# A change to a kernel

A Trainium2 kernel in raw Bass. Each change is traced through the code before it is run; then its result is given, and at the end why.

## The inputs

From the reference program:

~~~python
D_MODEL = 1024
BATCH = 1
SEQ = 256
DEPTH = 2
HEAD_DIM = 64
N_HEADS = D_MODEL // HEAD_DIM
D_FF = 4 * D_MODEL
DECAY_LORA = 64
AAA_LORA = 64
GATE_LORA = 160
N_SHIFT_MIX = 6
BLOCK_Q = 128
N_A_LAYERS = DEPTH // 2
N_B_LAYERS = DEPTH - N_A_LAYERS
NORM_EPS = 1e-6
GN_EPS = 64e-5
N_MIXERS = 2
NEG = -1e30
D_FF_2 = 4 * D_MODEL
RET_HEADS = 4
RET_DK = D_MODEL // RET_HEADS
RET_DV = 2 * RET_DK
RET_CHUNK = 128
RET_THETA = 10000.0
RET_IN = 2 * RET_HEADS * RET_DK + 2 * RET_HEADS * RET_DV
MOBA_HEADS = 8
MOBA_DH = D_MODEL // MOBA_HEADS
MOBA_BLOCK = 256
MOBA_TOPK = 3
MOBA_QCHUNK = 8
ROPE_THETA = 500000.0
ROPE_DIM = MOBA_DH // 4
MOBA_IN = 3 * MOBA_HEADS * MOBA_DH
_drawn_inputs = setup_inputs
def setup_inputs(seed=0):
    out = dict(first_inputs(seed))
    for name, value in second_inputs(seed + 1).items():
        if name != "x":
            out[name + "_2"] = value
    return out
def setup_inputs(seed=0):
    import zlib
    import numpy as np
    out = dict(_drawn_inputs(seed))
    spreads = {}
    factors = {'rwkv_w1': 8.0,
     'rwkv_w2': 8.0,
     'rwkv_a0': 2.977,
     'rwkv_a1': 3.052,
     'rwkv_a2': 3.171,
     'rwkv_k_k': 4.025,
     'rwkv_lnx_w': 2.787,
     'rwkv_lnx_b': 5.155,
     'kv_norm_g': 2.99,
     'k_norm_g': 5.84,
     'attn_norm_g': 5.918,
     'q_norm_g': 6.089,
     'ln_mlp_post_1_2': 2.787,
     'ln_mix_post_1_2': 2.904}
    for name, (base, spread) in spreads.items():
        noise = np.random.default_rng([zlib.crc32(name.encode()), seed]).standard_normal(out[name].shape)
        drawn = base * np.exp(spread * noise) if base else spread * noise
        out[name] = __import__('jax').numpy.asarray(drawn.astype(out[name].dtype))
    for name, factor in factors.items():
        out[name] = (out[name] * factor).astype(out[name].dtype)
    return out
~~~

## The kernel

This version passes the check below. Parts that the changes do not touch are left out, as marked.

~~~python
from contextlib import ExitStack
import numpy as np
import concourse.bass as bass
from concourse import mybir
F32 = mybir.dt.float32
F32R = mybir.dt.float32r
ACT = mybir.ActivationFunctionType
ALU = mybir.AluOpType
AXX = mybir.AxisListType.X
P = 128
D = 1024
T = 256
FF = 4096
MT = T // P
KT = D // P
RAW_RING, SPLIT_RING = 4, 2
# ... lines 17 to 22 stand in the diff
ROPE = 32
NORM_EPS, GN_EPS = 1e-6, 64e-5
NEG = -1e30
GEMMS = [("k", 8, 2), ("v", 8, 2), ("r", 8, 2), ("rwo", 8, 2), ("mlp0", 0, 0),
# ... lines 27 to 29 left out
READER = {"r": "act", "k": "act", "v": "act", "rwo": "sum", "fk": "act", "fv": "act", "fq": "act",
# ... lines 31 to 50 left out
U0, CHUNK0, READ_COUNT, UNITS = plan()
# ... lines 52 to 55 left out
TURNS = [("rwkv", "rwkv_norm_g", 8, True, 0), ("rwo", None, 8, False, 0), ("mlp0", "mlp_norm_g0", 8, True, 0),
# ... lines 57 to 74 left out
FEEDS = ("rwo", "mlp0", "kv", "attn", "mlp1", "ret", "mlp2", "moba", "mlp3")
def turn_bank(name, b):
    return (6, 7, 4, 5)[b] if name in FEEDS else 4 + b % 4
def constants():
    f = np.float32
    i = np.arange(P)
    c = {"ident": np.eye(P, dtype=f)}
# ... lines 82 to 94 stand in the diff
    c["head_spread"] = (i[:, None] == (32 * (h // 2 % 4) + 2 * (h // 8) + h % 2)[None, :]).astype(f)
    c["head_blocks"] = (i[:, None] // HD == i[None, :] // HD).astype(f)
    c["ones_row"] = np.ones((1, KT * T), f)
    causal = np.where(i[:, None] >= i[None, :], 0.0, NEG).astype(f)
    c["causal"] = np.concatenate([causal, np.zeros((P, P), f), causal], 1)
    h = np.arange(RET_H, dtype=f)
    lg = np.log(1.0 - 2.0 ** (-5.0 - h.astype(np.float64)))
    t = np.arange(T)
# ... lines 103 to 117 left out
CONST_KEEP = ["ident", "pair_masks", "scan_masks", "head_window", "head_blocks", "causal"]
def build(nc, a, out):
    with ExitStack() as ctx:
        def sb(name, shape, dt=F32):
            return ctx.enter_context(nc.sbuf_tensor(name, shape, dt))
        def sem(name):
            return ctx.enter_context(nc.semaphore(name))
# ... lines 125 to 131 left out
        keep = {n: sb(f"c_{n}", list(a[n].shape)) for n in CONST_KEEP if n != "causal"}
        ident = keep["ident"]
# ... lines 134 to 139 left out
        psum = [ctx.enter_context(nc.psum_tensor(f"bank{i}", [P, 512], F32)) for i in range(8)]
        def at(off, *dims):
            n = int(np.prod(dims))
            assert off + n <= NA, (off, dims)
            v = arena[:, off:off + n]
            names = "abcd"[:len(dims)]
            if len(dims) == 1:
                return v
            return v.rearrange(f"p ({' '.join(names)}) -> p {' '.join(names)}", **dict(zip(names, dims)))
# ... lines 149 to 160 left out
        bonus = small[:, 32:64]
# ... lines 162 to 177 left out
        E1, E2 = at(8240, KT * 2, LW), at(0, KT * 2, LW)
        kkT, sqT, rn = at(10496, KT, T), at(12544, KT, T), at(22784, T)
# ... lines 180 to 186 stand in the diff
        KB = at(9264, 4, P)
        KKSQ = at(14592, KT, T)
# ... lines 189 to 191 left out
        BONUS = raw[:, 2].rearrange("p k (a t) -> p (k a) t", a=2)
# ... lines 193 to 218 left out
        raw_landed = [sem(f"raw_landed{i}") for i in range(RAW_RING)]
        hi_done, lo_done, unit_used = sem("hi_done"), sem("lo_done"), sem("unit_used")
        acc_read = {"act": sem("acc_read_act"), "dve": sem("acc_read_dve")}
        spread_in = sem("spread_in")
        x_in = [sem(f"x_in{i}") for i in range(4)]
        ident_in, const_in, vecs_in, lora_in = sem("ident_in"), sem("const_in"), sem("vecs_in"), sem("lora_in")
        lnrow_in, fox_in, ret_in, moba_in = sem("lnrow_in"), sem("fox_in"), sem("ret_in"), sem("moba_in")
        post_in, out_done = sem("post_in"), sem("out_done")
        ss_done, ms_done, sd_done, rstd_done, xn_ready = (sem(n) for n in (
            "ss_done", "ms_done", "sd_done", "rstd_done", "xn_ready"))
        xn_act = sem("xn_act")
        turned, turned_hi, turned_lo, hT_ready = sem("turned"), sem("turned_hi"), sem("turned_lo"), sem("hT_ready")
        residual, eps_ready = sem("residual"), sem("eps_ready")
        row_ready, half_done = sem("row_ready"), sem("half_done")
        pss_done, pms_done, psd_done, ptmp_done = (sem(n) for n in (
            "pss_done", "pms_done", "psd_done", "ptmp_done"))
        up_done, up_low, up_sum, square_done, h_hi, h_lo = (sem(n) for n in (
            "up_done", "up_low", "up_sum", "square_done", "h_hi", "h_lo"))
        dve_step, pool_step = sem("dve_step"), sem("pool_step")
        first_mixed, first_hi, first_lo, mixed, mix_hi, mix_lo, lora1, lora1_act, lora2, lora2_read = (sem(n) for n in (
            "first_mixed", "first_hi", "first_lo", "mixed", "mix_hi", "mix_lo", "lora1", "lora1_act", "lora2", "lora2_read"))
        lw_ready, centred, exps_ready, sq_ready, sums_ready, sums_ms, sums_sd, rn_ready, rn_spread, spread_read = (
            sem(n) for n in ("lw_ready", "centred", "exps_ready", "sq_ready", "sums_ready", "sums_ms", "sums_sd",
                             "rn_ready", "rn_spread", "spread_read"))
        bonus_prod, bonus_sum, bonus_read, prepared, rho_ready, scale_ready = (sem(n) for n in (
            "bonus_prod", "bonus_sum", "bonus_read", "prepared", "rho_ready", "scale_ready"))
# ... lines 245 to 253 stand in the diff
                "keys_turned", "keys_ready", "state_prod", "state_ready"))
        kappa_ready, cleared = sem("kappa_ready"), sem("cleared")
        y_centred, y_squared, gn_ms, gn_sd, y_done, gate_ready = (sem(n) for n in (
            "y_centred", "y_squared", "gn_ms", "gn_sd", "y_done", "gate_ready"))
        wf_hi, wf_lo, f_prod, f_z, f_abs, f_ln, negc_ready, zeroed, bias_in = (sem(n) for n in (
            "wf_hi", "wf_lo", "f_prod", "f_z", "f_abs", "f_ln", "negc_ready", "zeroed", "bias_in"))
        logits, masked, maxed, expd, e_turned, pt_ready, av_prod, att_out = (sem(n) for n in (
            "logits", "masked", "maxed", "expd", "e_turned", "pt_ready", "av_prod", "att_out"))
        rope_swapped, rope_cos, roped = sem("rope_swapped"), sem("rope_cos"), sem("roped")
        rotated, scores, decayed, ret_prod, ret_ss, ret_ms, ret_sd, ret_out = (sem(n) for n in (
            "rotated", "scores", "decayed", "ret_prod", "ret_ss", "ret_ms", "ret_sd", "ret_out"))
        block = ctx.enter_context(nc.Block())
# ... lines 266 to 268 left out
        def _(sp):
# ... lines 270 to 278 left out
            sp.dma_start(ident[:, :], a["ident"]).then_inc(ident_in, 16)
# ... lines 280 to 285 left out
            for n in CONST_KEEP[1:-1]:
                sp.dma_start(keep[n][:, :], a[n]).then_inc(const_in, 16)
# ... lines 288 to 307 left out
        def _(act):
            done = [0]
            def hi_unit(u):
# ... lines 311 to 313 left out
                act.activation(whi[:, u % SPLIT_RING], raw[:, u % RAW_RING], ACT.Copy).then_inc(hi_done, 1)
# ... lines 315 to 331 left out
            def norm_first():
# ... lines 333 to 336 left out
                for f in range(2):
                    s = slice(f * UN, (f + 1) * UN)
                    act.activation(XN[:, 1, s], X[:, 1, s], ACT.Copy, scale=norm_rstd[:, 1:2]).then_inc(xn_act, 1)
            def fetch(func):
                act.activation(small[:, 0:1], eps_col, func)
            def turn_hi(name, banks=None):
                i = TI[name]
                _, g, kt, _, half = TURNS[i]
# ... lines 345 to 371 left out
            def by_token(dst, func=ACT.Copy):
                return lambda n, j, b: act.activation(dst[:, j, n * UN:(n + 1) * UN], b[:, :], func,
                                                      scale=norm_rstd[:, j:j + 1])
# ... lines 375 to 433 left out
            def attention(a0, heads, L, E, PT, name):
                for h in range(heads + 1):
                    if h < heads:
# ... lines 437 to 439 left out
                        for m in range(MT):
                            c0, c1 = (0, P) if m == 0 else (P, 3 * P)
# ... lines 442 to 447 left out
                    if h >= 1:
# ... lines 449 to 452 left out
                        act.activation(PT[:, g % 2], psum[2 + g % 2][:, 0:384], ACT.Copy).then_inc(pt_ready, 1)
# ... lines 454 to 463 left out
            for b in range(4):
# ... lines 465 to 467 left out
                act.activation(XH[:, 2 * b:2 * b + 2], XM[0][:, 2 * b:2 * b + 2], ACT.Copy).then_inc(first_hi, 1)
            def mix_to_hi(order, half):
                act.wait_ge(mixed, order)
                act.activation(XH[:, half * KT:(half + 1) * KT], XM[order % 2], ACT.Copy).then_inc(mix_hi, 1)
# ... lines 472 to 479 left out
            act.activation(ta[0:LORA, :], psum[5][0:LORA, 0:T], ACT.Copy).then_inc(lora1_act, 1)
# ... lines 481 to 485 left out
            for q, (dst, bias) in enumerate(((sT, "w0"), (aT, "a0"))):
# ... lines 487 to 492 left out
                if q == 0:
                    act.wait_ge(lora2_read, 4)
                    act.wait_ge(mix_lo, 2)
                    act.activation(lwT, sT, ACT.Copy, scale=-float(np.exp(-0.5))).then_inc(lw_ready, 1)
# ... lines 497 to 499 left out
            act.activation(E2, Lx, ACT.Exp, scale=-1.0).then_inc(exps_ready, 1)
# ... lines 501 to 504 left out
            for b in range(4):
                act.wait_ge(lora2, 8 + b + 1)
                act.activation(G[:, b // 2, (b % 2) * UN:(b % 2 + 1) * UN], psum[4 + b][:, :], ACT.Copy)\
# ... lines 508 to 512 left out
            def corner(c):
                for f in range(2):
# ... lines 515 to 520 stand in the diff
            def group_norm(r):
                act.wait_ge(y_centred, r + 1)
                act.activation(YQ, Y[:, r // 2, (r % 2) * UN:(r % 2 + 1) * UN], ACT.Square).then_inc(y_squared, 1)
                act.wait_ge(gn_ms, r + 1)
                act.activation(gn_var, gn_var, ACT.Sqrt).then_inc(gn_sd, 1)
# ... lines 526 to 545 stand in the diff
                    act.activation(SR[g % 2], psum[4][:, 0:256], ACT.Copy, scale=-1.0).then_inc(rhs_ready, 1)
                    if c == 0:
                        act.wait_ge(keys_turned, g + 1)
                        act.activation(KB, psum[6][:, :].rearrange("p (h s) -> p h s", h=4), ACT.Copy)\
                            .then_inc(keys_ready, 1)
                    act.wait_ge(sa_prod, G_ + 1)
                    act.activation(SA[g % 2], psum[4][:, 256:512], ACT.Copy).then_inc(sa_ready, 1)
                    if c and g == 3:
# ... lines 554 to 559 stand in the diff
            hi_upto(U0["rwo"] + 4 + 1)
            turn_hi("mlp0", (0, 1))
            hi_upto(U0["rwo"] + 4 + 2)
# ... lines 563 to 587 left out
            act.activation(WFH, wf.rearrange("p k n -> p (k n)"), ACT.Copy).then_inc(wf_hi, 1)
# ... lines 589 to 593 left out
            act.activation(fl[0:NH, :], fl[0:NH, :], ACT.Exp, scale=-1.0).then_inc(f_abs, 1)
            act.wait_ge(f_abs, 2)
            act.activation(fl[0:NH, :], fl[0:NH, :], ACT.Ln, bias=1.0).then_inc(f_ln, 1)
# ... lines 597 to 663 left out
        def _(dve):
            done = [0]
            steps = [0]
            def step(ins):
                steps[0] += 1
                ins.then_inc(dve_step, 1)
                dve.wait_ge(dve_step, steps[0])
# ... lines 671 to 674 left out
            def lo_upto(n):
                while done[0] < min(n, UNITS):
                    lo_unit(done[0])
                    done[0] += 1
# ... lines 679 to 704 left out
            def turn_lo(name, banks=None):
                i = TI[name]
                _, g, kt, _, half = TURNS[i]
# ... lines 708 to 815 left out
            def attention(a0, heads, scale, L, CAUSAL, dh, O, name):
                per = 512 // (MT * dh)
                for h in range(heads + 4):
                    if h < heads:
# ... lines 820 to 822 left out
                        dve.scalar_tensor_tensor(L[:, h % 2], psum[h % 2][:, 0:384], scale, CAUSAL,
                                                 ALU.mult, ALU.add).then_inc(masked, 1)
                        dve.wait_ge(masked, a0 + h + 1)
                        for m in range(MT):
                            c0, c1 = (0, P) if m == 0 else (P, 3 * P)
# ... lines 828 to 848 left out
            def mix_to_lo(j, order, half):
                dve.wait_ge(mix_hi, j)
                s = slice(half * KT, (half + 1) * KT)
                dve.tensor_tensor(XL[:, s], XM[order % 2], XH[:, s].bitcast(F32), ALU.subtract).then_inc(mix_lo, 1)
            def first_to_lo(b):
                dve.wait_ge(first_hi, b + 1)
                s = slice(2 * b, 2 * b + 2)
                dve.tensor_tensor(XL[:, s], XM[0][:, s], XH[:, s].bitcast(F32), ALU.subtract).then_inc(first_lo, 1)
# ... lines 857 to 895 left out
            dve.tensor_tensor(Lx, Lx, mids.broadcast_to((P, 2 * KT, LW)), ALU.subtract).then_inc(centred, 1)
# ... lines 897 to 908 left out
            dve.scalar_tensor_tensor(kT, sqT, 1.0, kT, ALU.add, ALU.mult).then_inc(prepared, 1)
# ... lines 910 to 920 left out
            b16 = BE.rearrange("p k (c t) -> p (k c) t", c=2)
            step(dve.tensor_tensor(aT, kkT, aT, ALU.mult))
            dve.tensor_tensor(b16, b16, E2[:, :, 1:LW], ALU.mult).then_inc(prepared, 1)
# ... lines 924 to 955 stand in the diff
                    dve.wait_ge(y_prod, G_ - 1)
                if c == 0 and g < 2:
                    dve.wait_ge(cleared, g + 1)
                for h in range(4):
                    dve.wait_ge(pair_prod, 4 * G_ + h + 1)
                    b = psum[h][:, 0:3 * P].rearrange("p (b t) -> p b t", b=3)
                    for rows, ts in ((slice(0, HD), slice(0, HD)), (slice(0, P), slice(HD, P))):
                        ins = dve.tensor_tensor(M2[g % 2][rows, h, :, ts], b[rows, :, ts], pm[rows, :, ts], ALU.mult)
                    ins.then_inc(pair_masked, 1)
            def state(g):
                dve.wait_ge(state_prod, g + 1)
                for pp in range(2):
                    p = 2 * g + pp
                    dve.scalar_tensor_tensor(S0[:, p], psum[7][:, pp * P:(pp + 1) * P], state_scale[:, p:p + 1],
                                             keep["head_blocks"][:, :], ALU.mult, ALU.mult).then_inc(state_ready, 1)
            def group_norm(r, part):
                y2 = Y[:, r // 2, (r % 2) * UN:(r % 2 + 1) * UN]
                y = y2.rearrange("p (h d) -> p h d", h=8)
                if part == 0:
                    dve.wait_ge(y_ready, 2 * r + 2)
                    step(dve.tensor_reduce(gn_mean, y, AXX, ALU.add))
                    step(dve.tensor_scalar(gn_mean, gn_mean, 1.0 / HD, None, ALU.mult))
                elif part == 1:
                    dve.tensor_tensor(y, y, gn_mean.unsqueeze(2).broadcast_to((P, 8, HD)), ALU.subtract)\
                        .then_inc(y_centred, 1)
                elif part == 2:
                    dve.wait_ge(y_squared, r + 1)
                    step(dve.tensor_reduce(gn_var, YQ.rearrange("p (h d) -> p h d", h=8), AXX, ALU.add))
                    dve.tensor_scalar(gn_var, gn_var, 1.0 / HD, GN_EPS, ALU.mult, ALU.add).then_inc(gn_ms, 1)
                elif part == 3:
                    dve.wait_ge(gn_sd, r + 1)
                    step(dve.reciprocal(gn_var, gn_var))
                    step(dve.tensor_tensor(y, y, gn_var.unsqueeze(2).broadcast_to((P, 8, HD)), ALU.mult))
                elif part == 4:
                    dve.wait_ge(gate_ready, r + 1)
                    step(dve.tensor_tensor(y2, y2, G[:, r // 2, (r % 2) * UN:(r % 2 + 1) * UN], ALU.mult))
                else:
                    dve.tensor_tensor(y2, y2, V[:, r // 2, (r % 2) * UN:(r % 2 + 1) * UN], ALU.add)\
                        .then_inc(y_done, 1)
            def first_work(i):
                if i < 2:
                    dve.wait_ge(acc_read["act"], READ_COUNT[CHUNK0["r"] + i][1])
                    q = slice(i * KT, (i + 1) * KT)
                    dve.tensor_tensor(AR[:, q, 1], r16[:, q], E1[:, q, 1:LW], ALU.mult).then_inc(rho_ready, 1)
                elif i == 2:
                    dve.wait_ge(rho_ready, 2)
                    dve.wait_ge(kappa_ready, 1)
                    dve.wait_ge(lo_done, U0["rwo"])
                    for p in range(KT):
                        ins = dve.scalar_tensor_tensor(BONUS[:, p].rearrange("p (c t) -> p c t", c=2),
# ... lines 1006 to 1030 stand in the diff
                group_norm(3, part)
            turn_lo("rwo", (0, 1))
            for part in range(3, 6):
                group_norm(3, part)
            turn_lo("rwo", (2, 3))
            residual_chunks("rwo", "mlp0")
# ... lines 1037 to 1047 left out
            dve.tensor_tensor(WFL, wf.rearrange("p k n -> p (k n)"), WFH.bitcast(F32), ALU.subtract).then_inc(wf_lo, 1)
# ... lines 1049 to 1065 left out
            dve.tensor_scalar(fz[0:NH, :], fz[0:NH, :], fbias[0:NH, :], None, ALU.add).then_inc(f_z, 1)
# ... lines 1067 to 1082 left out
            dve.tensor_scalar(negc[0:NH, :], fc[0:NH, :], -8.0, None, ALU.mult).then_inc(negc_ready, 1)
# ... lines 1084 to 1097 left out
            for i, (name, dst) in enumerate((("rq", rQ), ("rk", rK))):
                for n in range(2):
# ... lines 1100 to 1103 left out
                    for j in range(2):
# ... lines 1105 to 1111 left out
                        dve.tensor_tensor(dst[:, h, 1], rB[s][:, 0], rA[s][:, 1], ALU.add).then_inc(rotated, 1)
# ... lines 1113 to 1123 left out
            def head_norm(h):
                dve.wait_ge(ret_ss, 2 * h + 2)
                s = ret_sums[:, 2 * h:2 * h + 2]
                dve.tensor_scalar(s, s, 1.0 / RET_DV, NORM_EPS, ALU.mult, ALU.add).then_inc(ret_ms, 1)
# ... lines 1128 to 1169 left out
            def rope(i, name, src, b):
# ... lines 1171 to 1178 left out
                dve.tensor_tensor(x, mTMP[0:ROPE], mTMP2[0:ROPE], ALU.add).then_inc(roped, 1)
# ... lines 1180 to 1197 left out
        @block.gpsimd
        def _(pool):
            pool.wait_ge(const_in, 16 * (len(CONST_KEEP) - 2))
            pool.wait_ge(lora2, 12)
            pool.dma_start(SPREAD.rearrange("p k f -> p (k f)"), a["head_spread"]).then_inc(spread_in, 16)
            pool.wait_ge(prepared, 2)
# ... lines 1204 to 1216 stand in the diff
                v, gt = V[:, c, cols], G[:, c, cols]
                v3 = v.rearrange("p (h d) -> p h d", h=8)
                bs = bonus[:, c * NH + (r % 2) * 8:c * NH + (r % 2) * 8 + 8]
# ... lines 1220 to 1222 left out
                pool.tensor_tensor(v3, v3, bs.unsqueeze(2).broadcast_to((P, 8, HD)), ALU.mult).then_inc(pool_step, 1)
                pool.wait_ge(pool_step, n + 1)
                pool.tensor_tensor(v, v, LNROW[:, 1, cols], ALU.add).then_inc(pool_step, 1)
# ... lines 1226 to 1228 left out
                pool.tensor_tensor(gt, gt, LNROW[:, 0, cols], ALU.mult).then_inc(gate_ready, 1)
            first_turn(0)
            pool.wait_ge(rho_ready, 2)
            pool.memset(M2[0][HD:P, :, :, 0:HD].rearrange("p h b t -> p (h b) t"), 0.0).then_inc(cleared, 1)
# ... lines 1233 to 1239 stand in the diff
            for r in range(4):
# ... lines 1241 to 1243 left out
            pool.dma_start(fbias[0:NH, :], a["f_bias"]).then_inc(fox_in, 16)
# ... lines 1245 to 1268 left out
        def _(pe):
# ... lines 1270 to 1356 left out
            def mlp(i, after):
                b, name, t0 = U0[f"mlp{i}"], f"mlp{i}", 4 * MLP_STEPS * i
                def up(u, j, kg):
                    pe.wait_ge(lo_done, u + 1)
                    for f in range(UK):
                        t = 4 * j + f
                        bank = psum[up_bank(t)]
# ... lines 1364 to 1415 left out
            def head_spread(i, r):
                pe.wait_ge(rn_ready, i + 1)
                pe.wait_ge(spread_in, 16 if i == 0 else 32)
                for p in range(KT):
                    q, j = p // 4, p % 4
                    rows = slice(32 * j, 32 * j + 32)
# ... lines 1422 to 1425 left out
            def attention(a0, heads, dh, q_of, k_of, E, PT, V_, name, O):
                per = 512 // (MT * dh)
                def head_logits(h):
                    if h >= 2:
                        pe.wait_ge(masked, a0 + h - 1)
                    for m in range(MT):
                        c0, n = (0, P) if m == 0 else (P, T)
# ... lines 1433 to 1518 left out
            def half_tiles(c, f, blk):
                rows, ts = slice(f * HD, (f + 1) * HD), slice(c * P + blk * HD, c * P + (blk + 1) * HD)
                return rows, ts, slice(blk * HD, (blk + 1) * HD)
            def prepare(c):
# ... lines 1523 to 1526 left out
                else:
                    pe.wait_ge(sa_ready, 4)
                    pe.wait_ge(y_ready, 4)
                    pe.wait_ge(keys_ready, 4)
                    pe.wait_ge(state_ready, 8)
# ... lines 1532 to 1545 stand in the diff
                        ins = pe.matmul(psum[f][0:HD, p * HD:(p + 1) * HD], BE[rows, p, ts], AR[rows, 2 * p + c, 0, HD:P],
                                        start=(p == 0), stop=(p == KT - 1))
# ... lines 1548 to 1560 stand in the diff
                    pe.wait_ge(pair_masked, 4 * G_)
                for pp in range(2):
                    p = 2 * g + pp
                    for s, src in enumerate((kT, BE)):
                        for f in range(2):
                            rows = slice(f * HD, (f + 1) * HD)
# ... lines 1567 to 1570 left out
                            else:
                                pe.matmul(b[:, 2 * P:3 * P], w, AR[rows, 2 * p + c, 1], start=False, stop=True)\
                                    .then_inc(pair_prod, 1)
            def carried(c, g, bank, which):
                for pp in range(2):
                    p = 2 * g + pp
                    pe.matmul(psum[bank][:, pp * P:(pp + 1) * P], AR[:, 2 * p + c, which], S0[:, p],
                              start=(pp == 0), stop=False)
# ... lines 1579 to 1587 stand in the diff
                            pe.wait_ge(corner_ready, 2 * c + f + 1)
                            if c == 0 and f == 0:
# ... lines 1590 to 1630 stand in the diff
                    pe.wait_ge(pair_masked, 4 * G_ + 4)
                    if G_:
# ... lines 1633 to 1671 left out
                        ins = pe.matmul(psum[5][:, h * HD:(h + 1) * HD], M2[g % 2][:, h, 2],
                                        SA[g % 2][:, h * HD:(h + 1) * HD], start=False, stop=(h == 3))
# ... lines 1674 to 1679 stand in the diff
                            o = psum[7][:, pp * P:(pp + 1) * P]
                            pe.matmul(o, KB[:, pp], SA[g % 2][:, pp * P:(pp + 1) * P], start=(pp == 0), stop=False)
# ... lines 1682 to 1685 left out
            turn("rwo", Y, (0, 1))
# ... lines 1687 to 1705 left out
            for k in range(KT):
                cols = slice(k * NH, (k + 1) * NH)
                pe.matmul(psum[5][0:NH, :], WFH[:, cols], XHL[:, k].rearrange("p h t -> p (h t)"), start=(k == 0), stop=False)
                pe.matmul(psum[5][0:NH, 0:T], WFL[:, cols], XH[:, k], start=False, stop=(k == KT - 1))
            spread_row(norm_rstd, 6, 0, NH).then_inc(f_prod, 1)
# ... lines 1711 to 1803 left out
def laid_out(i):
    f = {k: np.asarray(v) for k, v in i.items()}
    o = {"x": f["x"].reshape(MT, P, D).transpose(1, 0, 2)}
    per = {"rwkv_norm_g": f["rwkv_norm_g"][0], "w0": f["rwkv_w0"][0], "a0": f["rwkv_a0"][0],
           "k_k": f["rwkv_k_k"][0], "k_a": f["rwkv_k_a"][0], "r_k": f["rwkv_r_k"][0],
           "kv_norm_g": f["kv_norm_g"], "k_norm_g": f["k_norm_g"], "attn_norm_g": f["attn_norm_g"][0],
           "q_norm_g": f["q_norm_g"][0], "mlp_norm_g0": f["mlp_norm_g"][0], "mlp_norm_g1": f["mlp_norm_g"][1],
           "ln_mix_pre_0": f["ln_mix_pre_0_2"], "ln_mlp_pre_0": f["ln_mlp_pre_0_2"],
           "ln_mix_pre_1": f["ln_mix_pre_1_2"], "ln_mlp_pre_1": f["ln_mlp_pre_1_2"]}
    per |= {f"mu{m}": f["rwkv_mu"][0, m] for m in range(6)}
    o["vecs"] = np.stack([per[n].reshape(KT, P).T for n in VECS], 1).reshape(P, -1)
    rows = {"lnx_w": f["rwkv_lnx_w"][0], "lnx_b": f["rwkv_lnx_b"][0]}
# ... lines 1816 to 1822 left out
    cols = np.arange(D).reshape(RET_H, P, 2).transpose(0, 2, 1).reshape(-1)
# ... lines 1824 to 1846 left out
~~~

## The check

Each version is built for the chip and then run in the instruction-level simulator with its race detector on. The run must end, and the outputs must be finite and agree with the reference within bounds. A version can fail by a data race, a semaphore race, a deadlock, NaN or inf, wrong values, a read of memory that it has not written, or a refusal by the build. The simulator fills memory that was never written with NaN and refuses most reads of bytes that still belong to an earlier tile.

## Change 1, to the kernel above

~~~diff
--- before.py
+++ after.py
@@ -17,6 +17,7 @@
 UK, UN = 4, 512
 NH = 16
 HD = 64
+SB = 32
 LORA, GATE = 64, 160
 RET_H, RET_DV = 4, 512
 MOBA_H, MOBA_D = 8, 128
@@ -82,13 +83,14 @@
     strict = (i[:, None] < i[None, :]).astype(f)
     incl = (i[:, None] <= i[None, :]).astype(f)
     c["pair_masks"] = np.concatenate([strict, incl, incl], 1)
-    j = np.arange(HD)
+    j = np.arange(SB)
     lm = []
-    for m in (1, 2, 4, 8, 16, 32):
+    for m in (1, 2, 4, 8, 16):
         b = j // m
         lm.append(((b[:, None] % 2 == 1) & (b[None, :] == b[:, None] - 1)).astype(f))
-    half = [strict[0:HD, 0:HD], -lm[0].T, -lm[0], np.eye(HD, dtype=f)] + lm[1:]
-    c["scan_masks"] = np.tile(np.concatenate(half, 1), (2, 1))
+    block = [strict[0:SB, 0:SB], -lm[0].T, -lm[0], np.eye(SB, dtype=f)] + lm[1:]
+    place = (np.arange(HD)[None, :] == (i % HD)[:, None]).astype(f)
+    c["scan_masks"] = np.concatenate([np.tile(np.concatenate(block, 1), (4, 1)), place], 1)
     c["head_window"] = np.zeros((P, 142), f)
     c["head_window"][i, 14 + i // HD] = 1.0
     h = np.arange(D) // HD
@@ -180,7 +182,13 @@
         AR = at(4128, KT * 2, 2, P)
         BE = aT
         Y = at(0, MT, D)
-        MB, X2, TI_, TT_ = (at(10496 + 1024 * i, 2, KT, HD) for i in range(4))
+        TI_, X2, T32, TT_ = (at(10496 + 1024 * i, 2, KT, HD) for i in range(4))
+        T32 = T32.rearrange("p f k s -> p f (k s)").rearrange("p f (w k s) -> p f w k s", w=2, s=SB)
+        TI32, TT32 = T32[:, :, 0], T32[:, :, 1]
+        A32 = TI_.rearrange("p f k s -> p f (k s)").rearrange("p f (w k s) -> p f w k s", w=2, s=SB)
+        MB, CA = A32[:, :, 0], A32[:, :, 1]
+        H32 = TT_.rearrange("p f k s -> p f (k s)").rearrange("p f (w k s) -> p f w k s", w=2, s=SB)
+        PM32, HN = H32[:, :, 0], H32[:, :, 1]
         PM = [at(1024, 2, KT, HD), at(8240, 2, KT, HD)]
         M2 = [at(14592, 4, 3, P), raw[:, 2].rearrange("p k n -> p (k n)")[:, UN:4 * UN].rearrange(
             "p (h b t) -> p h b t", h=4, b=3)]
@@ -245,9 +253,12 @@
         pair_prod, pair_masked, half_prod, half_masked, inv_prod, inv_doubled, step_prod, doubled = (sem(n) for n in (
             "pair_prod", "pair_masked", "half_prod", "half_masked", "inv_prod", "inv_doubled", "step_prod", "doubled"))
         beta_prod, beta_ready, turn_prod, ti_ready, tt_half, tt_ready, corner_prod, corner_ready, p1_prod, p1_ready, \
-            t12_prod, t12_ready, t22_ready = (sem(n) for n in (
+            t12_prod, t12_ready, t22_ready, ca_ready, hn_prod, hn_ready, ti64_prod, ti64_ready, tt64_prod, \
+            tt64_ready, bonus_copied, bonus_turned = (sem(n) for n in (
                 "beta_prod", "beta_ready", "turn_prod", "ti_ready", "tt_half", "tt_ready", "corner_prod",
-                "corner_ready", "p1_prod", "p1_ready", "t12_prod", "t12_ready", "t22_ready"))
+                "corner_ready", "p1_prod", "p1_ready", "t12_prod", "t12_ready", "t22_ready", "ca_ready",
+                "hn_prod", "hn_ready", "ti64_prod", "ti64_ready", "tt64_prod", "tt64_ready", "bonus_copied",
+                "bonus_turned"))
         rhs_prod, rhs_ready, sa_prod, sa_ready, y_prod, y_ready, keys_turned, keys_ready, state_prod, \
             state_ready = (sem(n) for n in (
                 "rhs_prod", "rhs_ready", "sa_prod", "sa_ready", "y_prod", "y_ready",
@@ -515,6 +526,10 @@
                     act.wait_ge(corner_prod, 2 * c + f + 1)
                     act.activation(X2[0:HD, f], psum[f][0:HD, :].rearrange("p (h s) -> p h s", h=KT), ACT.Copy)\
                         .then_inc(corner_ready, 1)
+                for f in range(2):
+                    act.wait_ge(beta_ready, 2 * c + f + 1)
+                    act.activation(CA[:, f], psum[4 + f][:, 256:512].rearrange("p (h s) -> p h s", h=KT), ACT.Copy)\
+                        .then_inc(ca_ready, 1)
             corner(0)
             read_chunk("r", 1, by_feature(rT))
             hi_upto(U0["rwo"] + 2)
@@ -526,20 +541,33 @@
             for c in range(2):
                 if c == 0:
                     act.wait_ge(bonus_sum, 1)
-                    act.activation(bonus, psum[7][:, 0:32], ACT.Copy).then_inc(bonus_read, 1)
+                    act.activation(rn, psum[7][:, 0:T], ACT.Copy).then_inc(bonus_copied, 1)
                 else:
                     corner(1)
-                    group_norm(0)
                     group_norm(1)
+                for f in range(2):
+                    act.wait_ge(hn_prod, 2 * c + f + 1)
+                    act.activation(HN[:, f], psum[f][:, 0:256].rearrange("p (h s) -> p h s", h=KT), ACT.Copy, scale=-1.0)\
+                        .then_inc(hn_ready, 1)
+                for f in range(2):
+                    act.wait_ge(ti64_prod, 2 * c + f + 1)
+                    act.activation(TI_[0:HD, f], psum[2 + f][0:HD, :].rearrange("p (h s) -> p h s", h=KT), ACT.Copy)\
+                        .then_inc(ti64_ready, 1)
                 for f in range(2):
                     act.wait_ge(p1_prod, 2 * c + f + 1)
                     act.activation(X2[HD:P, f], psum[f][HD:P, :].rearrange("p (h s) -> p h s", h=KT), ACT.Copy)\
                         .then_inc(p1_ready, 1)
                 for f in range(2):
                     act.wait_ge(t12_prod, 2 * c + f + 1)
-                    act.activation(PM[c][HD:P, f], TT_[HD:P, f], ACT.Copy).then_inc(t22_ready, 1)
                     act.activation(PM[c][0:HD, f], psum[2 + f][0:HD, :].rearrange("p (h s) -> p h s", h=KT),
                                    ACT.Copy, scale=-1.0).then_inc(t12_ready, 1)
+                if c == 0:
+                    act.wait_ge(bonus_turned, 1)
+                    for q in range(2):
+                        act.activation(
+                            bonus[:, q * NH:(q + 1) * NH].rearrange("p (b j f) -> p j b f", b=2, j=4),
+                            psum[7][:, T + q * P:T + (q + 1) * P].rearrange("p (j w) -> p j w", j=4)[:, :, 0:4]
+                            .rearrange("p j (b f) -> p j b f", b=2), ACT.Copy).then_inc(bonus_read, 1)
                 for g in range(4):
                     G_ = 4 * c + g
                     act.wait_ge(rhs_prod, G_ + 1)
@@ -554,6 +582,8 @@
                         group_norm(2)
                     act.wait_ge(y_prod, G_ + 1)
                     act.activation(Y[:, c, g * 256:(g + 1) * 256], psum[5][:, 0:256], ACT.Copy).then_inc(y_ready, 1)
+                if c == 0:
+                    group_norm(0)
             turn_hi("rwo", (0, 1))
             group_norm(3)
             turn_hi("rwo", (2, 3))
@@ -924,32 +954,38 @@
             dve.tensor_tensor(AR[:, :, 0], kk16, E1[:, :, 0:P], ALU.mult).then_inc(prepared, 1)
             dve.wait_ge(scale_ready, 1)
             dve.wait_ge(const_in, 16 * (len(CONST_KEEP) - 2))
-            masks = keep["scan_masks"][:, :].rearrange("p (i s) -> p i s", s=HD)
+            masks = keep["scan_masks"][:, 0:8 * SB].rearrange("p (i s) -> p i s", s=SB)
             pm = keep["pair_masks"][:, :].rearrange("p (b t) -> p b t", b=3)
             def eight(i):
-                return masks[:, i:i + 1].broadcast_to((P, KT, HD))
+                return masks[:, i:i + 1].broadcast_to((P, KT, SB))
             def bank8(b):
-                return psum[b][:, :].rearrange("p (h s) -> p h s", h=KT)
+                return psum[b][:, 0:KT * SB].rearrange("p (h s) -> p h s", h=KT)
             def prepare(c):
                 for f in range(2):
                     dve.wait_ge(beta_prod, 2 * c + f + 1)
                     dve.tensor_tensor(MB[:, f], bank8(4 + f), eight(0), ALU.mult).then_inc(beta_ready, 1)
                 for f in range(2):
                     dve.wait_ge(turn_prod, 2 * c + f + 1)
-                    step(dve.tensor_tensor(TI_[:, f], bank8(6 + f), eight(2), ALU.mult))
-                    dve.tensor_tensor(TI_[:, f], TI_[:, f], eight(3), ALU.add).then_inc(ti_ready, 1)
+                    step(dve.tensor_tensor(TI32[:, f], bank8(6 + f), eight(2), ALU.mult))
+                    dve.tensor_tensor(TI32[:, f], TI32[:, f], eight(3), ALU.add).then_inc(ti_ready, 1)
             def level(c, i, work):
                 for f in range(2):
-                    n = 10 * c + 2 * i + f
+                    n = 8 * c + 2 * i + f
                     dve.wait_ge(half_prod, n + 1)
-                    dve.tensor_tensor(PM[c][:, f], bank8(f), eight(4 + i), ALU.mult).then_inc(half_masked, 1)
+                    dve.tensor_tensor(PM32[:, f], bank8(f), eight(4 + i), ALU.mult).then_inc(half_masked, 1)
+                for f in range(2):
+                    n = 8 * c + 2 * i + f
+                    dve.wait_ge(inv_prod, n + 1)
+                    dve.tensor_tensor(TI32[:, f], TI32[:, f], bank8(2 + f), ALU.subtract).then_inc(inv_doubled, 1)
+                    dve.wait_ge(step_prod, n + 1)
+                    dve.tensor_tensor(TT32[:, f], TT32[:, f], bank8(4 + f), ALU.subtract).then_inc(doubled, 1)
                 work(i)
+            def last_level(c):
                 for f in range(2):
-                    n = 10 * c + 2 * i + f
-                    dve.wait_ge(inv_prod, n + 1)
-                    dve.tensor_tensor(TI_[:, f], TI_[:, f], bank8(2 + f), ALU.subtract).then_inc(inv_doubled, 1)
-                    dve.wait_ge(step_prod, n + 1)
-                    dve.tensor_tensor(TT_[:, f], TT_[:, f], bank8(4 + f), ALU.subtract).then_inc(doubled, 1)
+                    b = psum[4 + f][:, :].rearrange("p (h s) -> p h s", h=KT)
+                    dve.wait_ge(tt64_prod, 2 * c + f + 1)
+                    dve.tensor_copy(TT_[:, f], b).then_inc(tt64_ready, 1)
+                    dve.tensor_copy(PM[c][HD:P, f], b[HD:P]).then_inc(t22_ready, 1)
             def pair_mask(c, g):
                 G_ = 4 * c + g
                 if G_ >= 2:
@@ -1006,25 +1042,29 @@
                                                        AR[:, 2 * p:2 * p + 2, 1], gain("r_k", p),
                                                        k16[:, 2 * p:2 * p + 2], ALU.mult, ALU.mult)
                     ins.then_inc(bonus_prod, 1)
-                elif i == 3:
-                    lo_upto(U0["rwo"] + 2)
             def norm_work(i):
-                for r, part in ([(0, 0), (0, 1)], [(0, 2), (0, 3), (0, 4)], [(0, 5), (1, 0), (1, 1)],
-                                [(1, 2), (1, 3)], [(1, 4), (1, 5)])[i]:
+                for r, part in ([(0, 3), (0, 4)], [(0, 5), (1, 0), (1, 1)], [(1, 2), (1, 3)], [(1, 4), (1, 5)])[i]:
                     group_norm(r, part)
             prepare(0)
             dve.wait_ge(kappa_ready, 1)
             for c in range(2):
                 if c:
                     prepare(1)
-                for i in range(5):
+                for i in range(4):
                     level(c, i, norm_work if c else first_work)
+                last_level(c)
                 for g in range(4):
                     pair_mask(c, g)
                     if c == 0 and g:
                         state(g - 1)
+                        if g < 3:
+                            lo_upto(U0["rwo"] + g)
+                        else:
+                            group_norm(0, 0)
+                            group_norm(0, 1)
                 if c == 0:
                     state(3)
+                    group_norm(0, 2)
             for part in range(6):
                 group_norm(2, part)
             for part in range(3):
@@ -1204,13 +1244,13 @@
             pool.wait_ge(exps_ready, 2)
             pool.tensor_tensor(k16, k16, E2[:, :, 1:LW], ALU.mult).then_inc(kappa_ready, 1)
             def first_turn(c):
-                masks = keep["scan_masks"][:, :].rearrange("p (i s) -> p i s", s=HD)
+                masks = keep["scan_masks"][:, 0:8 * SB].rearrange("p (i s) -> p i s", s=SB)
                 for f in range(2):
                     pool.wait_ge(beta_ready, 2 * c + f + 1)
-                    pool.tensor_tensor(TT_[:, f], MB[:, f], masks[:, 1:2].broadcast_to((P, KT, HD)), ALU.mult)\
+                    pool.tensor_tensor(TT32[:, f], MB[:, f], masks[:, 1:2].broadcast_to((P, KT, SB)), ALU.mult)\
                         .then_inc(tt_half, 1)
                     pool.wait_ge(tt_half, 2 * c + f + 1)
-                    pool.tensor_tensor(TT_[:, f], TT_[:, f], masks[:, 3:4].broadcast_to((P, KT, HD)), ALU.add)\
+                    pool.tensor_tensor(TT32[:, f], TT32[:, f], masks[:, 3:4].broadcast_to((P, KT, SB)), ALU.add)\
                         .then_inc(tt_ready, 1)
             def gate(r):
                 c, cols, n = r // 2, slice((r % 2) * UN, (r % 2 + 1) * UN), 3 * r
@@ -1233,7 +1273,7 @@
             pool.wait_ge(lo_done, U0["rwo"])
             for i in range(2):
                 pool.dma_start(LNROW[:, i], a[ROWS[i]].partition_broadcast(P)).then_inc(lnrow_in, 16)
-            pool.wait_ge(bonus_read, 1)
+            pool.wait_ge(bonus_read, 2)
             pool.memset(M2[1][HD:P, :, :, 0:HD].rearrange("p h b t -> p (h b) t"), 0.0).then_inc(cleared, 1)
             first_turn(1)
             pool.wait_ge(lnrow_in, 32)
@@ -1532,14 +1572,21 @@
                     pe.wait_ge(pair_masked, 16)
                 for turned_ in range(2):
                     for p in range(KT):
-                        for f, blk in ((0, 0), (1, 1), (0, 1), (1, 0)):
-                            rows, ts, cols = half_tiles(c, f, blk)
-                            o = psum[4 + 2 * turned_ + f][cols, p * HD:(p + 1) * HD]
-                            be, kap = BE[rows, p, ts], AR[rows, 2 * p + c, 0, cols]
-                            ins = pe.matmul(o, kap if turned_ else be, be if turned_ else kap, start=(p == 0),
-                                            stop=(p == KT - 1))
-                            if p == KT - 1 and (f, blk) in ((0, 1), (1, 0)):
-                                ins.then_inc(turn_prod if turned_ else beta_prod, 1)
+                        for b in range(4):
+                            for f in range(2):
+                                rows, cols = slice(f * HD, (f + 1) * HD), slice(b * SB, (b + 1) * SB)
+                                ts = slice(c * P + b * SB, c * P + (b + 1) * SB)
+                                o = psum[4 + 2 * turned_ + f][cols, :].rearrange("p (w k s) -> p k w s", w=2, s=SB)[:, p]
+                                be, kap = BE[rows, p, ts], AR[rows, 2 * p + c, 0, cols]
+                                if turned_:
+                                    ins = pe.matmul(o[:, 0], kap, be, start=(p == 0), stop=(p == KT - 1))
+                                elif b % 2:
+                                    ins = pe.matmul(o[:, 0], be, kap, start=(p == 0), stop=(p == KT - 1))
+                                else:
+                                    kap = AR[rows, 2 * p + c, 0, b * SB:(b + 2) * SB].rearrange("p (w s) -> p w s", w=2)
+                                    ins = pe.matmul(o, be, kap, start=(p == 0), stop=(p == KT - 1))
+                                if p == KT - 1 and b == 3:
+                                    ins.then_inc(turn_prod if turned_ else beta_prod, 1)
                 for p in range(KT):
                     for f in range(2):
                         rows, ts, _ = half_tiles(c, f, 0)
@@ -1548,13 +1595,66 @@
                         if p == KT - 1:
                             ins.then_inc(corner_prod, 1)
             chunk("r", 1, "feature", 0, mid=(4, lambda: prepare(0)))
-            def both(bank, w, x, f):
+            def four(bank, w, x, f):
                 for p in range(KT):
-                    for blk in range(2):
-                        rows = slice(blk * HD, (blk + 1) * HD)
-                        ins = pe.matmul(psum[bank][rows, p * HD:(p + 1) * HD], w[rows, f, p], x[rows, f, p],
+                    for b in range(4):
+                        rows = slice(b * SB, (b + 1) * SB)
+                        ins = pe.matmul(psum[bank][rows, p * SB:(p + 1) * SB], w[rows, f, p], x[rows, f, p],
                                         start=(p == 0), stop=(p == KT - 1))
                 return ins
+            place = keep["scan_masks"][:, 8 * SB:8 * SB + HD]
+            def last_level(c):
+                for f in range(2):
+                    pe.wait_ge(inv_doubled, 8 * c + 6 + f + 1)
+                    for p in range(KT):
+                        for b in (0, 2):
+                            rows, out_ = slice(b * SB, (b + 1) * SB), slice((b + 1) * SB, (b + 2) * SB)
+                            ins = pe.matmul(psum[f][out_, p * SB:(p + 1) * SB], CA[rows, f, p], TI32[rows, f, p],
+                                            start=(p == 0), stop=(p == KT - 1))
+                    ins.then_inc(hn_prod, 1)
+                for f in range(2):
+                    pe.wait_ge(doubled, 8 * c + 6 + f + 1)
+                    for p in range(KT):
+                        for b in range(4):
+                            rows, cols = slice(b * SB, (b + 1) * SB), slice(p * HD, (p + 1) * HD)
+                            pe.matmul(psum[4 + f][rows, cols], TI32[rows, f, p], place[rows, :], start=(p == 0),
+                                      stop=(p == KT - 1 and b % 2 == 1))
+                        for b in range(2):
+                            rows, cols = slice(b * SB, (b + 1) * SB), slice(p * HD, (p + 1) * HD)
+                            pe.matmul(psum[2 + f][rows, cols], TT32[rows, f, p], place[rows, :], start=(p == 0),
+                                      stop=(p == KT - 1 and b == 0))
+                for f in range(2):
+                    pe.wait_ge(hn_ready, 2 * c + f + 1)
+                    for p in range(KT):
+                        c0 = p * HD
+                        ins = pe.matmul(psum[2 + f][SB:HD, c0:c0 + SB], TT32[SB:HD, f, p], HN[SB:HD, f, p], start=False,
+                                        stop=(p == KT - 1))
+                    ins.then_inc(ti64_prod, 1)
+                    for p in range(KT):
+                        c0 = p * HD + SB
+                        for b in (1, 3):
+                            rows, out_ = slice(b * SB, (b + 1) * SB), slice((b - 1) * SB, b * SB)
+                            ins = pe.matmul(psum[4 + f][out_, c0:c0 + SB], HN[rows, f, p], TT32[rows, f, p], start=False,
+                                            stop=(p == KT - 1))
+                    ins.then_inc(tt64_prod, 1)
+                for f in range(2):
+                    pe.wait_ge(ti64_ready, 2 * c + f + 1)
+                    for p in range(KT):
+                        ins = pe.matmul(psum[f][HD:P, p * HD:(p + 1) * HD], X2[0:HD, f, p], TI_[0:HD, f, p],
+                                        start=(p == 0), stop=(p == KT - 1))
+                    ins.then_inc(p1_prod, 1)
+                if c == 0:
+                    pe.wait_ge(bonus_copied, 1)
+                    for q in range(2):
+                        ins = pe.transpose(psum[7][:, T + q * P:T + (q + 1) * P], rn[:, q * P:(q + 1) * P], ident[:, :])
+                    ins.then_inc(bonus_turned, 1)
+                for f in range(2):
+                    pe.wait_ge(tt64_ready, 2 * c + f + 1)
+                    pe.wait_ge(p1_ready, 2 * c + f + 1)
+                    for p in range(KT):
+                        ins = pe.matmul(psum[2 + f][0:HD, p * HD:(p + 1) * HD], X2[HD:P, f, p], TT_[HD:P, f, p],
+                                        start=(p == 0), stop=(p == KT - 1))
+                    ins.then_inc(t12_prod, 1)
             def pair_products(c, g):
                 G_ = 4 * c + g
                 if g:
@@ -1579,9 +1679,9 @@
             for c in range(2):
                 if c:
                     prepare(1)
-                for i in range(5):
+                for i in range(4):
                     for f in range(2):
-                        n = 10 * c + 2 * i + f
+                        n = 8 * c + 2 * i + f
                         if i == 0:
                             pe.wait_ge(ti_ready, 2 * c + f + 1)
                             pe.wait_ge(tt_ready, 2 * c + f + 1)
@@ -1590,41 +1690,29 @@
                                 pe.wait_ge(acc_read["act"], READ_COUNT[CHUNK0["r"] + 1][1])
                         else:
                             pe.wait_ge(inv_doubled, n - 1)
-                        both(f, MB, TI_, f).then_inc(half_prod, 1)
-                    if c == 0 and i == 4:
-                        pe.wait_ge(bonus_prod, 1)
-                        for q in range(2 * KT):
-                            cq, p = q // KT, q % KT
-                            ins = pe.matmul(psum[7][:, 16 * cq + 2 * p:16 * cq + 2 * p + 2],
-                                            BONUS[:, p, cq * P:(cq + 1) * P], keep["head_window"][:, 14:16],
-                                            start=(q == 0), stop=(q == 2 * KT - 1))
-                        ins.then_inc(bonus_sum, 1)
+                        four(f, MB, TI32, f).then_inc(half_prod, 1)
                     for f in range(2):
-                        n = 10 * c + 2 * i + f
+                        n = 8 * c + 2 * i + f
                         pe.wait_ge(half_masked, n + 1)
                         if i:
                             pe.wait_ge(doubled, n - 1)
-                        both(2 + f, TT_, PM[c], f).then_inc(inv_prod, 1)
-                        both(4 + f, PM[c], TT_, f).then_inc(step_prod, 1)
-                for f in range(2):
-                    pe.wait_ge(inv_doubled, 10 * c + 8 + f + 1)
+                        else:
+                            pe.wait_ge(ca_ready, 2 * c + f + 1)
+                        four(2 + f, TT32, PM32, f).then_inc(inv_prod, 1)
+                        four(4 + f, PM32, TT32, f).then_inc(step_prod, 1)
+                if c == 0:
+                    pe.wait_ge(bonus_prod, 1)
                     for p in range(KT):
-                        ins = pe.matmul(psum[f][HD:P, p * HD:(p + 1) * HD], X2[0:HD, f, p], TI_[0:HD, f, p],
-                                        start=(p == 0), stop=(p == KT - 1))
-                    ins.then_inc(p1_prod, 1)
-                for f in range(2):
-                    pe.wait_ge(doubled, 10 * c + 8 + f + 1)
-                    pe.wait_ge(p1_ready, 2 * c + f + 1)
-                    for p in range(KT):
-                        ins = pe.matmul(psum[2 + f][0:HD, p * HD:(p + 1) * HD], X2[HD:P, f, p], TT_[HD:P, f, p],
-                                        start=(p == 0), stop=(p == KT - 1))
-                    ins.then_inc(t12_prod, 1)
+                        q, j = p // 4, p % 4
+                        ins = pe.matmul(psum[7][SB * j:SB * j + SB, 0:T], keep["head_window"][:, 14 - 2 * q:46 - 2 * q],
+                                        BONUS[:, p], start=(q == 0), stop=(q == 1))
+                    ins.then_inc(bonus_sum, 1)
+                last_level(c)
                 pe.wait_ge(t12_ready, 2 * c + 2)
                 pe.wait_ge(t22_ready, 2 * c + 2)
                 if c == 0:
                     pe.wait_ge(kappa_ready, 1)
                     pe.wait_ge(rho_ready, 2)
-                    pe.wait_ge(bonus_read, 1)
                 pair_products(c, 0)
                 for g in range(4):
                     G_ = 4 * c + g
@@ -1674,6 +1762,7 @@
                     ins.then_inc(y_prod, 1)
                     if c == 0:
                         pe.wait_ge(keys_ready, g + 1)
+                        pe.wait_ge(bonus_read, 2)
                         if g:
                             pe.wait_ge(state_ready, 2 * g)
                         for pp in range(2):
~~~

### Trace

1. Hunks in diff order.
 - `SB = 32` is added. `scan_masks` becomes 8 blocks of 32 columns plus a 64-column `place`.
 - The scan buffers at 10496..14591 are re-cut: A32 (MB, CA) shares `TI_`, T32 holds TI32 and TT32, and H32 (PM32, HN) shares `TT_`.
 - Nine semaphores are added.
 - ACT gains the CA, HN, ti64 and bonus copies. It loses the `t22_ready` copy, and group_norm(0) moves to the end of chunk 0.
 - DVE runs four levels of 32 plus `last_level`. `lo_upto` and the norm parts of r=0 move.
 - Pool's first_turn writes TT32, and its bonus wait becomes 2.
 - PE gets new beta products, `four`, `last_level` and a bonus product in bank 7. Its bonus wait moves ahead of the state product.

2. Masks. `block` has 4 + len(lm[1:]) = 4 + 4 = 8 entries of 32, so 256 columns. `eight(4+i)` with i = 3 reads index 7, the last. Tiling by 4 gives 128 rows, and `place` is 128 by 64. The total is 320 columns against 576 before, so SBUF shrinks. The new tuple has 22 targets and 22 strings. About 151 semaphores are named in the printed lines; the Trainium skill gives 256.

3. Beta product. For b=0, f=0, `o` is bank 4, partitions 0:32, with w=0 at p*32 and w=1 at 256+p*32. The moving operand is 64 columns viewed (2,32), so the shapes agree. For b=1 only w=0 is written. `start` at p=0 clears the bits of one bank × quadrant, as the Trainium skill says under PSUM, and every b owns its quadrant. Later p overwrite clear columns. Does CA read unwritten bytes in quadrants 1 and 3, columns 256:512? `G` was read from all of banks 4 and 5 earlier, so those bytes were written; the clear leaves data intact, and PE later uses only CA rows of b = 0, 2.

4. Do DVE and ACT meet in bank 4? ACT waits `beta_ready` 2c+f+1 first, which DVE posts on its mask product. PE writes bank 4+f at i=0 only after `ca_ready` 2c+f+1. Both sides are closed.

5. Does ACT's new wait on `beta_ready` block chunk "r"? corner(0) already waits for `corner_prod`, which PE issues after beta and turned products. read_chunk follows corner(0) with no hi_upto between, so the r splits were issued earlier. DVE reaches prepare(0) after `scale_ready`, whose producer is in lines left out.

6. Levels. n = 8c+2i+f: n=0 first, 5 for c=0,i=2,f=1, and 15 last. `half_prod` n+1 runs 1..16. The waits at n−1 refer to the same f one level earlier (n−2, plus 1). PM32 is rewritten after `half_prod` n+1, which PE posts after all previous step products, and matmuls complete in order. Nothing overlaps.

7. Last level, reads. `inv_doubled` 8c+7, 8c+8 covers TI32. Bank f is free since PE waited for `half_masked`. Out quadrant 1 gets CA.T @ TI32 = N21·TI11, and ACT copies it with scale −1. `place` puts even blocks in columns 0:32 and odd blocks in 32:64, with zeros in the other half. So `start=False` adds TT32.T@HN onto zeros in bank 2+f at c0:c0+32 of rows 32:64, and HN.T@TT32 in bank 4+f at columns 32:64 of rows of b−1. Those are the lower-left block and its transpose. The bits are set there by the placement, so both add correctly.

8. Two row tiles touch bank 4+f quadrant 0: b=0 placement, then b=1 correction. Can they overlap? For f=0 the whole f=1 placement (48 matmuls) and eight bank-2 products lie between; for f=1 even more. With in-order issue a few ns apart on row tiles, the earlier one has drained.

9. Aliases. ACT's write of `TI_[0:HD,f]` covers MB and CA. CA's reads precede `ti64_prod` on PE, and pool's MB reads precede `tt_ready`, on which PE waited. DVE's write of `TT_[:,f]` covers PM32 and HN; HN's last read is before `tt64_prod`. T32 at 12544 lies on sqT, which kT consumed before prepare. PM[0] at 1024 lies on E2, and DVE waits for `kappa_ready` before it. PM[1] on E1 is written only in c=1, after rho.

10. p1 and t12. p1 writes bank f rows 64:128 after `hn_ready` (ACT's read) and `ti64_ready`. t12 writes bank 2+f rows 0:64 after `ti64_ready`, with TT_ under `tt64_ready`. Rhs use of bank 4 follows `t22_ready` 2c+2, now posted by DVE on its second read of bank 5, after both its reads of bank 4. That count has one producer only.

11. Bonus. Window slice 14−2q:46−2q puts ones at columns 2q and 2q+1, so row 32j+2q+f holds head 8q+2j+f. All four quadrants get 32 rows, so `rn` copies no unwritten PSUM. The transposes wait for `bonus_copied` and write columns 256:512. ACT reads w = 0:4 split as (b f) into `(b j f)`, head 8b+2j+f, which matches. Bank 7's earlier reader is DVE at `ti_ready` 2, and its next writer waits for `bonus_read` 2. Pool clears M2[1] over BONUS after the same 2, and DVE's pair_mask(0,1) waits for `cleared` 2. Neighbours of `rn` at 22784 are in lines left out.

12. Could those waits circle? PE in g=0 asks for `bonus_read` 2, which ACT posts before its g loop after `bonus_turned`, issued by PE before t12. No cycle.

13. group_norm(0). DVE parts 0 and 1 run at g=3 after `y_ready` 2. ACT reaches its part after y copy 4, then needs `gn_ms` 1, which DVE posts after state(3). State(3) needs PE with `keys_ready` 4, already posted. Then norm_work has four entries for i = 0..3. Part (0,4) needs `gate_ready` 1, from pool after first_turn(1), which needs only `beta_ready` 3 and 4. ACT group_norm(1) sits before HN. The address of YQ, now written while the g=3 state product may run, is in a line left out.

14. `lo_upto(rwo+1)` and `(rwo+2)` move to g=1 and g=2. ACT's hi_upto(rwo+2) ran before the loop, and rwo's first use is after it. No wait is lost.

15. Weighing. No printed line gives a fault. The riskiest new access is the in-place reuse of `TT_` over PM32 and HN, closed by `dve.wait_ge(tt64_prod, 2 * c + f + 1)`. Remaining doubt rests on the unseen neighbours of YQ and `rn`, where a data race would be the likeliest form. The forecast is a pass.

Verdict before the run: it passes the check (chance of passing: 77 in 100).

### Result

The version failed with a data race.

~~~text
PsumBankConflict: PSUM bank conflict (core 0): PE WRITE(bank4) and the earlier PE WRITE(bank4) both use PSUM bank 4, partitions 0-31, and nothing orders them: the earlier instruction is PE instruction #1563 and engine PE is only synchronized with PE instructions through #1504. PSUM collision: two Tensor Engine matmuls from different row tiles (stationary operands at SBUF partitions 0 and 32, tiling mode 32x32) write the same PSUM bank quadrant (partitions 0-31 and 0-31) without ordering. The PE array runs different row tiles of one tiling mode concurrently; on trn2 this is NRT error 1004 (PSUM_COLLISION) at 4 or more fp32 columns per matmul and silently wrong sums at 1-2 columns.
Prior Instruction I-6693 :  PE Matmult out=[dt.float32@bank4_set+448:[[512, 32], [1, 64]]] in=[dt.float32@c_scan_masks_set+256:[[320, 32], [1, 64]], dt.float32@arena_set+12768:[[24320, 32], [1, 32]]] start_tensor_calc=False stop_tensor_calc=False tile_size=(32, 32) tile_position=(0, 0) 
Current Instruction I-6757 :  PE Matmult out=[dt.float32@bank4_set+32:[[512, 32], [1, 32]]] in=[dt.float32@arena_set+791040:[[24320, 32], [1, 32]], dt.float32@arena_set+792064:[[24320, 32], [1, 32]]] start_tensor_calc=False stop_tensor_calc=False tile_size=(32, 32) tile_position=(32, 0) 
~~~

## Why change 1 failed

Another version passed the same check. Against the failing version:

~~~diff
--- before.py
+++ after.py
@@ -254,11 +254,11 @@
             "pair_prod", "pair_masked", "half_prod", "half_masked", "inv_prod", "inv_doubled", "step_prod", "doubled"))
         beta_prod, beta_ready, turn_prod, ti_ready, tt_half, tt_ready, corner_prod, corner_ready, p1_prod, p1_ready, \
             t12_prod, t12_ready, t22_ready, ca_ready, hn_prod, hn_ready, ti64_prod, ti64_ready, tt64_prod, \
-            tt64_ready, bonus_copied, bonus_turned = (sem(n) for n in (
+            tt64_ready, bonus_copied, bonus_turned, placed = (sem(n) for n in (
                 "beta_prod", "beta_ready", "turn_prod", "ti_ready", "tt_half", "tt_ready", "corner_prod",
                 "corner_ready", "p1_prod", "p1_ready", "t12_prod", "t12_ready", "t22_ready", "ca_ready",
                 "hn_prod", "hn_ready", "ti64_prod", "ti64_ready", "tt64_prod", "tt64_ready", "bonus_copied",
-                "bonus_turned"))
+                "bonus_turned", "placed"))
         rhs_prod, rhs_ready, sa_prod, sa_ready, y_prod, y_ready, keys_turned, keys_ready, state_prod, \
             state_ready = (sem(n) for n in (
                 "rhs_prod", "rhs_ready", "sa_prod", "sa_ready", "y_prod", "y_ready",
@@ -1621,10 +1621,12 @@
                                       stop=(p == KT - 1 and b % 2 == 1))
                         for b in range(2):
                             rows, cols = slice(b * SB, (b + 1) * SB), slice(p * HD, (p + 1) * HD)
-                            pe.matmul(psum[2 + f][rows, cols], TT32[rows, f, p], place[rows, :], start=(p == 0),
-                                      stop=(p == KT - 1 and b == 0))
+                            ins = pe.matmul(psum[2 + f][rows, cols], TT32[rows, f, p], place[rows, :], start=(p == 0),
+                                            stop=(p == KT - 1 and b == 0))
+                    ins.then_inc(placed, 1)
                 for f in range(2):
                     pe.wait_ge(hn_ready, 2 * c + f + 1)
+                    pe.wait_ge(placed, 2 * c + f + 1)
                     for p in range(KT):
                         c0 = p * HD
                         ins = pe.matmul(psum[2 + f][SB:HD, c0:c0 + SB], TT32[SB:HD, f, p], HN[SB:HD, f, p], start=False,
~~~

In `last_level`, the `place` loop writes bank `4 + f` with `rows` as both stationary rows and output rows, so b=0 runs on row tile 0 into partitions 0-31. The correction `pe.matmul(psum[4 + f][out_, c0:c0 + SB], HN[rows, f, p], TT32[rows, f, p]` uses b=1, row tile 32, into the same partitions.

The message's operands confirm this: I-6693 reads 12768 = 12544+7*32, which is `TI32` f=0, p=7. I-6757 streams 12800 (`TT32`) against 13824 (`HN`), both from partition 32.

The correction's only PE-related waits lead back to `hn_prod` of f=0. Before #1563 come 42 placements of f=0 and 16 HN products of f=1 (#1505 to #1562), so the last HN product of f=0 is #1504, exactly the message's limit.

The rule is in the message and the PSUM page of the Trainium skill: row tiles may not access one bank together, and software must order them.

`ins.then_inc(placed, 1)` plus `pe.wait_ge(placed, 2 * c + f + 1)` cures it. The increment sits on the last placement, and matmuls complete in program order.

On a chip, 61 matmuls lie between the named pair. No page says whether that distance suffices, so harm is unclear (not run).

The trace in hindsight. Step 8 found the right pair and dismissed it: "With in-order issue a few ns apart on row tiles, the earlier one has drained." Distance was taken for order. The Trainium skill leaves row-tile ordering to software synchronization, and the printed loop has no wait on a PE increment issued after the placement: `hn_ready` answers `hn_prod`, posted before it.

"For f=1 even more" is also false. After placement p=7, b=0 of f=1 come 5 placements, 8+16 corrections of f=0 and 8 bank-3 corrections: 37 matmuls, against 5+48+8 = 61 for f=0.

The step missed that b=2 and b=3 meet the same way in partitions 64-95. Step 15 then named the `TT_` reuse as the riskiest access and dropped this one from its doubts, placing a possible race on unseen neighbours.

To carry over. When a change splits matmuls into row tiles and one result quadrant of a bank gets writes, in one tiling mode, from stationary operands at different start partitions, look for a semaphore wait that covers the earlier write, or an explicit drain, between the two; intervening matmuls in queue order are not synchronization.
